# A change to a kernel

A Trainium2 kernel in raw Bass. Each change is traced through the code before it is run; then its result is given, and at the end why.

## The inputs

From the reference program:

~~~python
D_MODEL = 1024
BATCH = 1
SEQ = 256
DEPTH = 2
N_META = 16
EPS = 1e-6
SSD_D_INNER = 2 * D_MODEL
SSD_HEAD_DIM = 64
SSD_HEADS = SSD_D_INNER // SSD_HEAD_DIM
SSD_GROUPS = 8
SSD_HPG = SSD_HEADS // SSD_GROUPS
SSD_STATE = 128
SSD_CONV = 4
SSD_CHUNK = 128
SSD_CONV_DIM = SSD_D_INNER + 2 * SSD_GROUPS * SSD_STATE
SSD_IN_DIM = SSD_D_INNER + SSD_CONV_DIM + SSD_HEADS
MLA_HEADS = 16
MLA_NOPE = 64
MLA_ROPE = 32
MLA_V = 64
MLA_QK = MLA_NOPE + MLA_ROPE
MLA_Q_RANK = 384
MLA_KV_RANK = 256
MLA_IN_DIM = MLA_Q_RANK + MLA_KV_RANK + MLA_ROPE
ROPE_THETA = 10000.0
ATTN_BLOCK = 128
D_FF = 4 * D_MODEL
N_SSD_LAYERS = (DEPTH + 1) // 2
N_MLA_LAYERS = DEPTH // 2
N_MEM = 256
RMS_EPS = 1e-6
N_SUBNORMS = 6
ML_HEADS = 4
ML_QK_DIM = D_MODEL // 2 // ML_HEADS
ML_V_DIM = D_MODEL // ML_HEADS
ML_CHUNK = 64
ML_GATE_CAP = 15.0
ML_IN_WIDTH = 2 * ML_HEADS * ML_QK_DIM + 2 * D_MODEL + 2 * ML_HEADS
SB_HEADS = 16
SB_HEAD_DIM = D_MODEL // SB_HEADS
SB_BLOCK = 128
XA_HEADS = 4
def setup_inputs(seed=0):
    out = dict(first_inputs(seed))
    for name, value in second_inputs(seed + 1).items():
        if name != "x":
            out[name + "_2"] = value
    return out
def setup_inputs(seed=0):
    import zlib
    import numpy as np
    out = dict(_drawn_inputs(seed))
    spreads = {}
    factors = {'ssd_norm': 2.672,
     'mla_q_a_norm': 8.0,
     'mla_kv_a_norm': 8.0,
     'mla_q_norm': 8.0,
     'mla_k_norm': 8.0,
     'mem_norm_gain_2': 28.159,
     'ml_head_gain_2': 51.136,
     'norm_gains_2': 4.818}
    for name, (base, spread) in spreads.items():
        noise = np.random.default_rng([zlib.crc32(name.encode()), seed]).standard_normal(out[name].shape)
        drawn = base * np.exp(spread * noise) if base else spread * noise
        out[name] = __import__('jax').numpy.asarray(drawn.astype(out[name].dtype))
    for name, factor in factors.items():
        out[name] = (out[name] * factor).astype(out[name].dtype)
    return out
~~~

## The kernel

This version passes the check below. Parts that the changes do not touch are left out, as marked.

~~~python
from contextlib import ExitStack
import concourse.bass as bass
from concourse import mybir
ALU = mybir.AluOpType
ACT = mybir.ActivationFunctionType
AX = mybir.AxisListType
F32 = mybir.dt.float32
F32R = mybir.dt.float32r
T1 = 272
T2 = 256
NMETA = 16
TILES = [(0, 16), (16, 128), (144, 128)]
QUART = [(0, 6), (6, 6), (12, 5), (17, 5)]
COLS = {}
_at = 0
for _n, _w in [("eps", 1), ("one", 1), ("ident", 128), ("tri", 128), ("ntge", 128), ("nones", 128), ("ones", 128),
               ("m384", 384), ("s384", 384), ("n384", 384), ("msk2", 272), ("sel", 31),
               ("cos", 272), ("sin", 272), ("onerow", 256),
               ("lnmix", 16), ("lnmlp", 16), ("convw", 128), ("convb", 32), ("dtb", 1), ("alog", 1), ("ssdd", 16),
               ("ssdn", 16), ("qan", 3), ("kvan", 2), ("qn", 1), ("kn", 1), ("memn", 8), ("ng", 96), ("gatb", 1),
               ("hg", 8)]:
    COLS[_n] = (_at, _w)
    _at += _w
NCOL = _at
WSHAPE = {
    "dt": (1, 1, 8), "ssd": (1, 48, 8), "ssdo": (2, 8, 8),
    "up0": (1, 32, 8), "down0": (4, 8, 8), "up1": (1, 32, 8), "down1": (4, 8, 8),
    "mlain": (1, 6, 8), "wqb": (1, 16, 3), "wk": (1, 8, 2), "wv": (1, 8, 2), "mlao": (1, 8, 8),
    "gate": (1, 1, 8), "mlin": (1, 24, 8), "mlo": (1, 8, 8), "sbqkv": (1, 24, 8), "sbo": (1, 8, 8),
    "xq0": (1, 8, 8), "xkv0": (1, 16, 8), "xo0": (1, 8, 8), "xq1": (1, 8, 8), "xkv1": (1, 16, 8), "xo1": (1, 8, 8),
    "gu0": (1, 44, 8), "gu1": (1, 44, 8),
    "fd0_6": (2, 8, 6), "fd0_5": (2, 8, 5), "fd1_6": (2, 8, 6), "fd1_5": (2, 8, 5),
}
NRAW = 4
NWS = 4
LEAD = 3
LEAD_LO = 2
class Program:
    def __init__(self, sem):
        self.sem = sem
        self.queues = {e: [] for e in ("pe", "act", "dve", "pool", "sp")}
        self.seen = {e: {} for e in self.queues}
        self.stage("init")
    def stage(self, name):
        self.cur = {e: [self.sem(f"{e}_{name}"), 0] for e in ("pe", "act", "dve", "pool")}
    def do(self, e, fn, waits, inc=True):
        q = self.queues[e]
        seen = self.seen[e]
        for w in flat(waits):
            s, n = w
            if seen.get(s.name, 0) < n:
                seen[s.name] = n
                q.append(waiting(s, n))
        if not inc:
            q.append(fn)
            return None
        c = self.cur[e]
        c[1] += 1
        q.append(counting(fn, c[0]))
        return (c[0], c[1])
def waiting(s, n):
    return lambda eng: eng.wait_ge(s, n)
def counting(fn, s):
    return lambda eng: fn(eng).then_inc(s, 1)
def flat(ws):
    for w in ws:
        if w is None:
            continue
        if isinstance(w, list):
            yield from flat(w)
        else:
            yield w
class Slot:
    def __init__(self, ap):
        self.ap = ap
        self.free = []
        self.tok = None
class Ring:
    def __init__(self, aps):
        self.slots = [Slot(a) for a in aps]
        self.n = 0
    def next(self):
        s = self.slots[self.n % len(self.slots)]
        self.n += 1
        return s
def build_program(nc, cpack, xin, memin, W, out, plan, record):
    with ExitStack() as ctx:
        tag = "plan_" if plan is None else ""
        def sb(name, shape, dt=F32):
            return ctx.enter_context(nc.sbuf_tensor(tag + name, shape, dt))
        def sem(name):
            return ctx.enter_context(nc.semaphore(tag + name))
        P = Program(sem)
        cp = sb("cp", [128, NCOL])
        def cc(name, i=0, w=None, p0=0, p1=128):
            a, full = COLS[name]
            return cp[p0:p1, a + i:a + i + (full - i if w is None else w)]
        X = sb("X", [128, 8, T1])
        HNH = sb("HNH", [128, 8, T1], F32R)
        HNL = sb("HNL", [128, 8, T1], F32R)
        ASH = sb("ASH", [128, 16, T1], F32R)
        ASL = sb("ASL", [128, 16, T1], F32R)
        RAW = sb("RAW", [128, NRAW, 1024])
        WH = sb("WH", [128, NWS, 1024], F32R)
        WL = sb("WL", [128, NWS, 1024], F32R)
        SCR = sb("SCR", [128, 16128])
        Rbuf = sb("Rbuf", [128, 8, T1])
        SQ = sb("SQ", [128, 3, T1])
        TMP = sb("TMP", [128, 8, T1])
        banks = [ctx.enter_context(nc.psum_tensor(f"{tag}pb{i}", [128, 512], F32)) for i in range(8)]
# ... lines 111 to 119 left out
        def mm(o, l, r, start, stop, waits=(), inc=True, skip=False):
            return P.do("pe", lambda e: e.matmul(o, l, r, start=start, stop=stop, skip_group_check=skip), waits, inc)
        def tp(o, i, waits=(), inc=True):
            n = i.shape[0]
            idn = cc("ident", 0, n, 0, n)
            return P.do("pe", lambda e: e.transpose(o, i, idn), waits, inc)
        def act(o, i, f, waits=(), scale=1.0, bias=0.0, accum=None):
            if accum is None:
                return P.do("act", lambda e: e.activation(o, i, f, bias=bias, scale=scale), waits)
            return P.do("act", lambda e: e.activation(o, i, f, bias=bias, scale=scale, accum_out=accum), waits)
        def tt(eng, o, a, b, op, waits=()):
            return P.do(eng, lambda e: e.tensor_tensor(o, a, b, op), waits)
        def ts(eng, o, a, s1, op0, s2=None, op1=None, waits=()):
            if op1 is None:
                return P.do(eng, lambda e: e.tensor_scalar(o, a, s1, None, op0), waits)
            return P.do(eng, lambda e: e.tensor_scalar(o, a, s1, s2, op0, op1), waits)
        def stt(eng, o, a, s, b, op0, op1, waits=()):
            return P.do(eng, lambda e: e.scalar_tensor_tensor(out=o, in0=a, scalar=s, in1=b, op0=op0, op1=op1), waits)
        def copy(eng, o, a, waits=()):
            if eng == "act":
                return act(o, a, ACT.Copy, waits)
            return P.do(eng, lambda e: e.tensor_copy(o, a), waits)
        def recip(o, a, waits=()):
            return P.do("dve", lambda e: e.reciprocal(o, a), waits)
        def red(o, a, op, negate, waits=()):
            return P.do("dve", lambda e: e.tensor_reduce(o, a, AX.X, op, negate=negate), waits)
        def mset(eng, o, v, waits=()):
            return P.do(eng, lambda e: e.memset(o, v), waits)
        def bc(ap, n):
            return ap.unsqueeze(1).broadcast_to([ap.shape[0], n, ap.shape[1]])
        def bl(ap, n):
            return ap.unsqueeze(2).broadcast_to([ap.shape[0], ap.shape[1], n])
        s_in = [sem(f"s_in{i}") for i in range(3)]
        s_raw = [sem(f"s_raw{i}") for i in range(NRAW)]
        s_out = sem("s_out")
        def dma(o, i, s, waits=()):
            P.do("sp", lambda e: e.dma_start(o, i).then_inc(s, 16), waits, inc=False)
        dma(cp[:, :], cpack, s_in[0])
        dma(X[:, :, :], xin, s_in[1])
        t_cp = (s_in[0], 16)
        t_x = (s_in[1], 16)
        def tables(name):
            P.queues["act"].append(lambda e: e.preload_act_table_set(name))
        st = {"load": 0, "hi": 0, "lo": 0, "use": 0}
        hi_tok = {}
        split_tok = {}
        used_tok = {}
        def load(i):
            name, r, m = plan[i]
            kc = WSHAPE[name][2]
            w = [split_tok[i - NRAW]] if i >= NRAW else []
            dma(RAW[:, i % NRAW, 0:kc * 128], W[name][r, m], s_raw[i % NRAW], w)
        def high_part(i):
            n = WSHAPE[plan[i][0]][2] * 128
            raw = RAW[:, i % NRAW, 0:n]
            wh = WH[:, i % NWS, 0:n]
            t = act(wh, raw, ACT.Copy, [(s_raw[i % NRAW], 16 * (i // NRAW + 1)),
                                        used_tok[i - NWS] if i >= NWS else None])
            hi_tok[i] = t
        def low_part(i):
            n = WSHAPE[plan[i][0]][2] * 128
            raw = RAW[:, i % NRAW, 0:n]
            wh = WH[:, i % NWS, 0:n]
            wl = WL[:, i % NWS, 0:n]
            split_tok[i] = tt("dve", wl, raw, wh.bitcast(F32), ALU.subtract, [hi_tok[i]])
        def piece(name, r, m):
            i = st["use"]
            st["use"] += 1
            if record is not None:
                record.append((name, r, m))
                split_tok[i] = None
                return i
            assert plan[i] == (name, r, m)
            while st["hi"] < min(i + LEAD + 1, len(plan)) or st["lo"] < min(i + LEAD_LO + 1, len(plan)):
                while st["load"] < len(plan) and (st["load"] < NRAW or st["load"] - NRAW in split_tok):
                    load(st["load"])
                    st["load"] += 1
                if st["hi"] < min(i + LEAD + 1, len(plan)) and st["hi"] < st["load"]:
                    high_part(st["hi"])
                    st["hi"] += 1
                if st["lo"] < min(i + LEAD_LO + 1, st["hi"]):
                    low_part(st["lo"])
                    st["lo"] += 1
            return i
        def block(name, m, xs, T, rows=(0,)):
            b = dring.next()
            o = b.ap[:, 0:T]
            n = 0
            for r in rows:
                i = piece(name, r, m)
                kc = WSHAPE[name][2]
                for k in range(kc):
                    xh, xl, tx = xs[n]
                    w = [b.free if n == 0 else None, split_tok[i] if k == 0 else None, tx]
                    s = i % NWS
                    wh = WH[:, s, k * 128:(k + 1) * 128]
                    wl = WL[:, s, k * 128:(k + 1) * 128]
                    n += 1
                    mm(o, wh, xh, n == 1, False, w, inc=False)
                    mm(o, wh, xl, False, False, inc=False)
                    t = mm(o, wl, xh, False, n == len(xs), inc=(k == kc - 1))
                used_tok[i] = t
            b.tok = t
            return b
        def split_x(src, g, h, l, waits, lo_eng="dve"):
            if g is None:
                t = act(h, src, ACT.Copy, waits)
                return tt(lo_eng, l, src, h.bitcast(F32), ALU.subtract, [t] + list(waits))
            t = act(h, src, ACT.Copy, waits, scale=g)
            return stt(lo_eng, l, src, g, h.bitcast(F32), ALU.mult, ALU.subtract, [t] + list(waits))
        class Sums:
            def __init__(self, T):
                self.T, self.b, self.n, self.pend, self.tok = T, nring.next(), 0, None, None
            def feed(self, a, tok):
                q = SQring.next()
                p = a.shape[0]
                t = act(q.ap[0:p, 0:self.T], a, ACT.Square, [tok, q.free])
                self.flush(False)
                self.pend = (q, p, t)
            def flush(self, last):
                if self.pend:
                    q, p, t = self.pend
                    self.tok = mm(self.b.ap[:, 0:self.T], cc("ones", 0, 128, 0, p), q.ap[0:p, 0:self.T],
                                  self.n == 0, last, [t, self.b.free if self.n == 0 else None])
                    q.free = [self.tok]
                    self.n += 1
            def table(self, D, ring=Rring):
                self.flush(True)
                r = ring.next()
                ra = r.ap[:, 0:self.T]
                t = act(ra, self.b.ap[:, 0:self.T], ACT.Ln, [self.tok, r.free, t_cp], scale=1.0 / D, bias=cc("eps"))
                r.tok = act(ra, ra, ACT.Exp, [t], scale=-0.5)
                self.r, self.D = r, D
            def refined(self):
                r = self.r
                r.tok = newton(r.ap[:, 0:self.T], self.b.ap[:, 0:self.T], self.D, r.tok)
                self.b.free = [r.tok]
                return r
            def end(self, D, ring=Rring):
                self.table(D, ring)
                return self.refined()
        def inv_rms(chunks, D, T, ring=Rring):
            sums = Sums(T)
            for a, tok in chunks:
                sums.feed(a, tok)
            return sums.end(D, ring)
        def newton(r, ss, D, t, dst=None):
            w = tring.next()
            wa = w.ap[0:r.shape[0], 0:r.shape[1]]
            t = stt("dve", wa, ss, 1e-6 * D, r, ALU.add, ALU.mult, [t, w.free])
            t = stt("dve", wa, wa, -0.5 / D, r, ALU.mult, ALU.mult, [t])
            t = stt("dve", r if dst is None else dst, wa, 1.5, r, ALU.add, ALU.mult, [t])
            w.free = [t]
            return t
        xt = [t_x] * 8
        hn = {"free": []}
        class NormIn:
            def __init__(self, gname, gi, t0, T):
                self.g, self.t0, self.T, self.xs, self.sums = (gname, gi), t0, T, [], Sums(T)
            def feed(self, c):
                gname, gi = self.g
                x = X[:, c, self.t0:self.t0 + self.T]
                h, l = HNH[:, c, 0:self.T], HNL[:, c, 0:self.T]
                self.xs.append((h, l, split_x(x, cc(gname, gi * 8 + c, 1), h, l, [xt[c], t_cp, hn["free"]])))
                self.sums.feed(x, xt[c])
            def end(self):
                return self.xs, self.sums.end(1024, Lring)
        def half_tanh(u, T, tok):
            e = tring.next()
            return e, act(e.ap[:, 0:T], u, ACT.Tanh, [tok, e.free])
        def run(coros):
            for c in list(coros):
                if next(c, "end") == "end":
                    coros.remove(c)
        def finish(coros):
            while coros:
                run(coros)
        scr_free = [[]]
        P.stage("ssd")
        at = [0]
        def carve(*shape):
            n = 1
            for s in shape:
                n *= s
            a = SCR[:, at[0]:at[0] + n]
            at[0] += n
            assert at[0] <= 16128, at[0]
            if len(shape) == 2:
                return a.rearrange("p (a b) -> p a b", b=shape[1])
            if len(shape) == 3:
                return a.rearrange("p (a b c) -> p a b c", b=shape[1], c=shape[2])
            return a
        U = carve(2, T1 + 3)
        G6 = carve(2, 6, T1)
        YB = carve(2, 2, T1)
        dtT = carve(6, T1)
        dtk = carve(3, 32)
        adk = carve(3, 32)
        acs = carve(3, 32)
        dte = carve(2, 32)
        dec = carve(32)
        aex = carve(1)
        cbm = carve(2, 128)
        xdt = carve(2, 256)
        xdd = carve(256)
        btk = carve(2, 128)
        EE = carve(2, 512)
        CE = carve(512)
        STA = carve(2, 256)
        ni = NormIn("lnmix", 0, 0, T1)
        for c in range(8):
            ni.feed(c)
        xs, R = ni.end()
        Rt = R.ap[:, 0:T1]
        t_pad = mset("pool", U[:, :, 0:3], 0.0)
        t_pad = ts("pool", cc("convw"), cc("convw"), 0.5, ALU.mult, waits=[t_cp])
        t_pad = ts("pool", cc("convb"), cc("convb"), 0.5, ALU.mult)
        b = block("dt", 0, xs, T1)
        u = dtT[0:32, 0, :]
        t = tt("dve", u, b.ap[0:32, 0:T1], Rt[0:32, :], ALU.mult, [b.tok, R.tok])
        b.free = [t]
        t = ts("dve", u, u, cc("dtb", 0, 1, 0, 32), ALU.add, waits=[t, t_cp])
        t = act(dtT[0:32, 1, :], u, ACT.Abs, [t])
        t = act(dtT[0:32, 1, :], dtT[0:32, 1, :], ACT.Exp, [t], scale=-1.0)
        t1 = act(dtT[0:32, 2, :], dtT[0:32, 1, :], ACT.Ln, [t], bias=cc("one", 0, 1, 0, 32))
        t2 = ts("dve", dtT[0:32, 3, :], dtT[0:32, 1, :], 1.0, ALU.add, waits=[t])
        t3 = stt("dve", dtT[0:32, 4, :], dtT[0:32, 3, :], -1.0, dtT[0:32, 1, :], ALU.add, ALU.subtract, [t2, t1])
        t4 = recip(dtT[0:32, 3, :], dtT[0:32, 3, :], [t3])
        t5 = tt("dve", dtT[0:32, 4, :], dtT[0:32, 4, :], dtT[0:32, 3, :], ALU.mult, [t4])
        t6 = stt("dve", dtT[0:32, 2, :], u, 0.0, dtT[0:32, 2, :], ALU.max, ALU.add, [t1, t5])
        t_dt = tt("dve", dtT[0:32, 0, :], dtT[0:32, 2, :], dtT[0:32, 4, :], ALU.subtract, [t6])
        t_ae = act(aex[0:32, :], cc("alog", 0, 1, 0, 32), ACT.Exp, [t_cp])
        t_adt = ts("dve", dtT[0:32, 5, :], dtT[0:32, 0, :], aex[0:32, 0:1], ALU.mult, -1.0, ALU.mult,
                   [t_dt, t_ae])
        def dt_core():
            b = aring.next()
            for i, (o, L) in enumerate(TILES):
                tp(b.ap[0:L, 64 * i:64 * i + 32], dtT[0:32, 0, o:o + L], [t_adt, b.free], inc=False)
                t = tp(b.ap[0:L, 64 * i + 32:64 * i + 64], dtT[0:32, 5, o:o + L])
            for i, (o, L) in enumerate(TILES):
                copy("dve", dtk[0:L, i, :], b.ap[0:L, 64 * i:64 * i + 32], [t])
                t_k = copy("dve", adk[0:L, i, :], b.ap[0:L, 64 * i + 32:64 * i + 64])
            b.free = [t_k]
            yield
            b = aring.next()
            for i, (o, L) in enumerate(TILES):
                mm(b.ap[0:L, 64 * i:64 * i + 32], cc("tri", 0, L, 0, L), adk[0:L, i, :], True, True,
                   [t_k, b.free], inc=False)
                t = mm(b.ap[:, 64 * i + 32:64 * i + 64], cc("ones", 0, 128, 0, L), adk[0:L, i, :], True, True)
            for i, (o, L) in enumerate(TILES):
                t2 = copy("dve", acs[0:L, i, :], b.ap[0:L, 64 * i:64 * i + 32], [t])
                if i < 2:
                    t2 = tt("dve", dte[0:L, i, :], b.ap[0:L, 64 * i + 32:64 * i + 64], acs[0:L, i, :],
                            ALU.subtract, [t2])
                    t3 = act(dte[0:L, i, :], dte[0:L, i, :], ACT.Exp, [t2])
            t4 = act(dec[:, :], b.ap[:, 96:128], ACT.Exp, [t, t2])
            b.free = [t4, t2]
            dtd["tok"] = [t2, t3, t4, t_k]
        dtd = {"tok": None}
        gfree = [[], []]
        yfree = [[], []]
        ufree = [[], []]
        nU = [0]
        s_free = {"cbm": [[], []], "xdt": [[], []], "xdd": [], "btk": [[], []], "EE": [[], []], "CE": [],
                  "STA": [[], []]}
        def silu_to(dst, u, T, tok, w):
            e, t = half_tanh(u, T, tok)
            t = stt("dve", dst, e.ap[:, 0:T], 1.0, u, ALU.add, ALU.mult, [t, w])
            e.free = [t]
            return t
        late = []
        def conv_block(ch, b, dst, w):
            j = nU[0] % 2
            nU[0] += 1
            t = tt("dve", U[:, j, 3:3 + T1], b.ap[:, 0:T1], Rt, ALU.mult, [b.tok, R.tok, ufree[j], t_pad])
            b.free = [t]
            v = tring.next()
            va = v.ap[:, 0:T1]
            t = ts("dve", va, U[:, j, 3:3 + T1], cc("convw", 96 + ch, 1), ALU.mult, cc("convb", ch, 1), ALU.add,
                   [t, v.free])
            for k in range(3):
                t = stt("dve", va, U[:, j, k:k + T1], cc("convw", 32 * k + ch, 1), va, ALU.mult, ALU.add, [t])
            ufree[j] = [t]
            return v, t
        def ssd_core(g, G, gtok, s):
            y = YB[:, s]
            ytok = [None, None]
            sttok = None
            prep = {}
            def prepare(i):
                o, L = TILES[i]
                q = i % 2
                b = aring.next()
                mm(b.ap[0:L, 0:L], G[:, 2, o:o + L], G[:, 3, o:o + L], True, True, [b.free, gtok[2], gtok[3]],
                   inc=False)
                tp(b.ap[0:L, 128:256], G[:, 0, o:o + L], [gtok[0]], inc=False)
                t = tp(b.ap[0:L, 256:384], G[:, 1, o:o + L], [gtok[1]])
                if i < 2:
                    t = tp(b.ap[0:L, 384:512], G[:, 2, o:o + L])
                a = aring.next()
                for h in range(4):
                    ta = mm(a.ap[:, 128 * h:128 * h + L],
                            adk[0:L, i, 4 * g + h:4 * g + h + 1].broadcast_to([L, 128]),
                            cc("tri", 0, L, 0, L), True, True, [a.free, dtd["tok"]], inc=(h == 3))
                t1 = tt("dve", cbm[0:L, q, 0:L], b.ap[0:L, 0:L], cc("tri", 0, L, 0, L), ALU.mult,
                        [t, s_free["cbm"][q]])
                xd = xdt[0:L, q, :].rearrange("p (h d) -> p h d", h=4)
                t2 = tt("dve", xd, b.ap[0:L, 128:384].rearrange("p (h d) -> p h d", h=4),
                        bl(dtk[0:L, i, 4 * g:4 * g + 4], 64), ALU.mult, [s_free["xdt"][q], dtd["tok"]])
                t3 = None
                if i < 2:
                    t3 = copy("dve", btk[0:L, i, :], b.ap[0:L, 384:512], [s_free["btk"][i]])
                    t3b = tt("dve", xdd[0:L, :].rearrange("p (h d) -> p h d", h=4), xd,
                             bl(dte[0:L, i, 4 * g:4 * g + 4], 64), ALU.mult, [t2, s_free["xdd"]])
                    t3 = [t3, t3b]
                b.free = [t3, t2]
                tce = None
                A4 = a.ap[:, :].rearrange("p (h l) -> p h l", h=4)
                if i:
                    te = act(CE[:, :], a.ap[:, :], ACT.Exp, [ta, s_free["CE"]])
                    tce = tt("pool", CE[:, :].rearrange("p (h l) -> p h l", h=4),
                             CE[:, :].rearrange("p (h l) -> p h l", h=4), bc(G[:, 3, o:o + L], 4), ALU.mult,
                             [te])
                    ta = te
                E4 = EE[:, q, :].rearrange("p (h l) -> p h l", h=4)
                for h in range(4):
                    td = ts("dve", E4[0:L, h, 0:L], A4[0:L, h, 0:L], acs[0:L, i, 4 * g + h:4 * g + h + 1],
                            ALU.subtract, 0.0, ALU.min, [ta, s_free["EE"][q]])
                a.free = [td, ta]
                te = act(E4[0:L, :, 0:L], E4[0:L, :, 0:L], ACT.Exp, [td])
                prep[i] = [te, t2, t3, tce, t1]
            def weigh(i):
                o, L = TILES[i]
                q = i % 2
                E4 = EE[:, q, :].rearrange("p (h l) -> p h l", h=4)
                tm = tt("dve", E4[0:L, :, 0:L], E4[0:L, :, 0:L], bc(cbm[0:L, q, 0:L], 4), ALU.mult,
                        [prep[i][0], prep[i][4]])
                s_free["cbm"][q] = [tm]
                prep[i][0] = tm
            def apply(i):
                o, L = TILES[i]
                q = i % 2
                tm, t2, t3, tce, _ = prep[i]
                yb = aring.next()
                E4 = EE[:, q, :].rearrange("p (h l) -> p h l", h=4)
                for h in range(4):
                    o_ = yb.ap[64 * (h % 2):64 * (h % 2) + 64, 128 * (h // 2):128 * (h // 2) + L]
                    t = mm(o_, xdt[0:L, q, 64 * h:64 * h + 64], E4[0:L, h, 0:L], True, i == 0,
                           [yb.free, tm, t2], inc=(h == 3 and i == 0))
                    if i:
                        t = mm(o_, STA[:, i - 1, 64 * h:64 * h + 64], CE[:, 128 * h:128 * h + 128], False, True,
                               [sttok, tce], inc=(h == 3))
                s_free["EE"][q] = [t]
                s_free["xdt"][q] = [t]
                if i:
                    s_free["CE"] = [t]
                    s_free["STA"][i - 1] = [t]
                sbk = ts_ = None
                if i < 2:
                    sbk = aring.next()
                    ts_ = mm(sbk.ap[:, 0:256], btk[0:L, i, :], xdd[0:L, :], True, True, [sbk.free, t3])
                    s_free["xdd"] = [ts_]
                    s_free["btk"][i] = [ts_]
                prep[i] = (yb, t, sbk, ts_)
            def take(i):
                nonlocal sttok
                o, L = TILES[i]
                yb, t, sbk, ts_ = prep[i]
                for c in range(2):
                    ty = stt("dve", y[:, c, o:o + L], G[:, c, o:o + L], cc("ssdd", 2 * g + c, 1),
                             yb.ap[:, 128 * c:128 * c + L], ALU.mult, ALU.add, [t, yfree[s]])
                    ytok[c] = ty
                yb.free = [ty]
                if i < 2:
                    if i == 0:
                        sttok = copy("dve", STA[:, 0, :], sbk.ap[:, 0:256], [ts_, s_free["STA"][0]])
                    else:
                        v = STA[:, 1, :].rearrange("p (h d) -> p h d", h=4)
                        tv = tt("dve", v, STA[:, 0, :].rearrange("p (h d) -> p h d", h=4),
                                bl(dec[:, 4 * g:4 * g + 4], 64), ALU.mult, [s_free["STA"][1], dtd["tok"]])
                        sttok = tt("dve", STA[:, 1, :], STA[:, 1, :], sbk.ap[:, 0:256], ALU.add, [tv, ts_])
                        s_free["STA"][0] = [s_free["STA"][0], tv]
                    sbk.free = [sttok]
            yield
            prepare(0)
            yield
            weigh(0)
            yield
            apply(0)
            prepare(1)
            yield
            take(0)
            weigh(1)
            yield
            apply(1)
            yield
            take(1)
            yield
            prepare(2)
            yield
            weigh(2)
            yield
            apply(2)
            yield
            take(2)
            t = tt("dve", y[:, :, :], y[:, :, :], G[:, 4:6, :], ALU.mult, [ytok, gtok[4], gtok[5]])
            gfree[s] = [t]
            yield
            sums = Sums(T1)
            for c in range(2):
                sums.feed(y[:, c, :], t)
            yield
            sums.table(256)
            yield
            r = sums.refined()
            for c in range(2):
                v = tring.next()
                tv = tt("dve", v.ap[:, 0:T1], y[:, c, :], r.ap[:, 0:T1], ALU.mult, [r.tok, v.free])
                ca = 2 * g + c
                t2 = split_x(v.ap[:, 0:T1], cc("ssdn", ca, 1), ASH[:, ca, 0:T1], ASL[:, ca, 0:T1],
                             [tv, as_free[ca]])
                v.free = [t2]
                as_tok[ca] = t2
            r.free = [tv]
            yfree[s] = [tv]
        as_tok = [None] * 16
        def silu_end(v, e, te, dst, w, gtok, j):
            gtok[j] = stt("dve", dst, e.ap[:, 0:T1], 1.0, v.ap[:, 0:T1], ALU.add, ALU.mult, [te, w])
            e.free = v.free = [gtok[j]]
        coros = [dt_core()]
        run(coros)
        for g in range(8):
            s = g % 2
            G = G6[:, s]
            gtok = [None] * 6
            for j in range(6):
                run(coros)
                b = block("ssd", 6 * g + j, xs, T1)
                if j < 4:
                    ch = 2 * g + j if j < 2 else (16 + g if j == 2 else 24 + g)
                    v, t = conv_block(ch, b, G[:, j, :], gfree[s])
                else:
                    v = tring.next()
                    t = stt("dve", v.ap[:, 0:T1], b.ap[:, 0:T1], 0.5, Rt, ALU.mult, ALU.mult, [b.tok, v.free])
                    b.free = [t]
                e, te = half_tanh(v.ap[:, 0:T1], T1, t)
                if late:
                    silu_end(*late.pop())
                late.append((v, e, te, G[:, j, :], gfree[s], gtok, j))
                hn["free"] = [b.tok]
                run(coros)
            coros.append(ssd_core(g, G, gtok, s))
        silu_end(*late.pop())
        R.free = [gtok[5]]
        def down_to_x(name, xs, T, t0, rows=(0,), scale=None, ni=None):
            for m in range(8):
                b = block(name, m, xs, T, rows)
                d = X[:, m, t0:t0 + T]
                if scale is None:
                    t = tt("dve", d, d, b.ap[:, 0:T], ALU.add, [b.tok, xt[m]])
                    b.free = [t]
                else:
                    v = tring.next()
                    t = tt("dve", v.ap[:, 0:T], b.ap[:, 0:T], scale.ap[:, 0:T], ALU.mult, [b.tok, v.free, scale.tok])
                    b.free = [t]
                    scale.free = [t]
                    t = tt("pool", d, d, v.ap[:, 0:T], ALU.add, [t, xt[m]])
                    v.free = [t]
                xt[m] = t
                if ni:
                    ni.feed(m)
            return b.tok
        finish(coros)
        ax = [(ASH[:, c, 0:T1], ASL[:, c, 0:T1], as_tok[c]) for c in range(16)]
        ni = NormIn("lnmlp", 0, 0, T1)
        t = down_to_x("ssdo", ax, T1, 0, rows=(0, 1), ni=ni)
        for c in range(16):
            as_free[c] = [t]
        def mlp(layer, ni, nxt):
            P.stage(f"mlp{layer}")
            xs, R = ni.end()
            R2 = Lring.next()
            R2.tok = tt("dve", R2.ap[:, 0:T1], R.ap[:, 0:T1], R.ap[:, 0:T1], ALU.mult, [R.tok, R2.free])
            R.free = [R2.tok]
            toks = [None] * 16
            def up(q):
                for j in range(8):
                    b = block(f"up{layer}", 8 * q + j, xs, T1)
                    c = (q % 2) * 8 + j
                    v = tring.next()
                    va = v.ap[:, 0:T1]
                    t = act(va, b.ap[:, 0:T1], ACT.Relu, [b.tok, v.free])
                    b.free = [t]
                    t = tt("pool", va, va, va, ALU.mult, [t])
                    toks[c] = split_x(va, None, ASH[:, c, 0:T1], ASL[:, c, 0:T1], [t, as_free[c]])
                    v.free = [toks[c]]
                hn["free"] = [b.tok]
            def down(q, ni=None):
                ax = [(ASH[:, c, 0:T1], ASL[:, c, 0:T1], toks[c]) for c in range((q % 2) * 8, (q % 2) * 8 + 8)]
                t = down_to_x(f"down{layer}", ax, T1, 0, rows=(q,), scale=R2, ni=ni)
                for c in range((q % 2) * 8, (q % 2) * 8 + 8):
                    as_free[c] = [t]
            up(0)
            up(1)
            down(0)
            up(2)
            down(1)
            up(3)
            down(2)
            ni = NormIn(*nxt)
            down(3, ni)
            return ni
        ni = mlp(0, ni, ("lnmix", 1, 0, T1))
# ... lines 633 to 642 left out
        Qt = carve(3, T1)
        xs, R = ni.end()
        Rt = R.ap[:, 0:T1]
        qtok = []
        for j in range(6):
            b = block("mlain", j, xs, T1)
            if j < 5:
                t = tt("dve", ql[:, j, :], b.ap[:, 0:T1], Rt, ALU.mult, [b.tok, R.tok])
                qtok.append(t)
            else:
                t_kpe = tt("dve", kpr[64:128, 0, :], b.ap[64:128, 0:T1], Rt[64:128, :], ALU.mult, [b.tok, R.tok])
# ... lines 654 to 656 left out
        R.free = [t]
        lx = []
        for j in range(5):
            g = cc("qan", j, 1) if j < 3 else cc("kvan", j - 3, 1)
            t = split_x(ql[:, j, :], g, ASH[:, j, 0:T1], ASL[:, j, 0:T1], [qtok[j], as_free[j]])
            lx.append((ASH[:, j, 0:T1], ASL[:, j, 0:T1], t))
        Rkv = inv_rms([(ql[:, j, :], qtok[j]) for j in range(3, 5)], 256, T1, Lring)
        def column_sums(b, c, q, p, first, last, waits, inc):
            for i, o in enumerate((0, 16, 144)):
                t = mm(b.ap[:, c + i:c + i + 1], q[0:p, o:o + 128], cc("ones", 0, 1, 0, p), first, last,
                       waits, inc=inc and i == 2)
            return t
        RC = carve(16)
        qs = []
        for j in range(3):
            q = SQring.next()
            t = act(q.ap[:, 0:T1], ql[:, j, :], ACT.Square, [qtok[j], q.free])
            qs.append((q, t))
        b = aring.next()
        for i, o in enumerate((0, 16, 144)):
            for j in range(3):
                q, t = qs[j]
                t = mm(b.ap[:, i:i + 1], q.ap[:, o:o + 128], cc("ones", 0, 1), j == 0, j == 2, [t, b.free])
                q.free = [t]
        t = act(RC[:, 0:3], b.ap[:, 0:3], ACT.Ln, [t], scale=1.0 / 384, bias=cc("eps"))
        t = act(RC[:, 0:3], RC[:, 0:3], ACT.Exp, [t], scale=-0.5)
        t = newton(RC[:, 0:3], b.ap[:, 0:3], 384, t)
        b.free = [t]
        t_rc = tt("dve", RC[:, 3:6], RC[:, 0:3], RC[:, 0:3], ALU.mult, [t])
        t_ksq = act(kpr[64:96, 1, :], kpr[64:96, 0, :], ACT.Square, [t_kpe])
        t = ts("dve", kpr[64:128, 0, :], kpr[64:128, 0, :], cc("kn", 0, 1, 64, 128), ALU.mult, waits=[t_ksq])
        v = tring.next()
        t3 = tt("dve", v.ap[64:96, 0:T1], kpr[96:128, 0, :], cc("sin", 0, T1, 96, 128), ALU.mult, [t, v.free])
        t4 = tt("dve", kpr[64:96, 0, :], kpr[64:96, 0, :], cc("cos", 0, T1, 64, 96), ALU.mult, [t])
        t_kpr = tt("dve", kpr[64:96, 0, :], kpr[64:96, 0, :], v.ap[64:96, 0:T1], ALU.add, [t3, t4])
        v.free = [t_kpr]
        ktok = [None] * 16
        vfree = [[], []]
        vtok = []
        def v_core(c, s, tv):
            b = aring.next()
            for i, (o, L) in enumerate(TILES):
                t = tp(b.ap[0:L, 128 * i:128 * i + 128], vT[:, s, o:o + L], [tv, b.free], inc=(i == 2))
            vfree[s] = [t]
            for i, (o, L) in enumerate(TILES):
                t2 = copy("dve", vtk[0:L, i, 128 * c:128 * c + 128], b.ap[0:L, 128 * i:128 * i + 128], [t])
            b.free = [t2]
            vtok.append(t2)
            yield
        ksum = {}
        def k_core(h, t_n):
            q = SQring.next()
            t = act(q.ap[0:64, 0:T1], Kt[0:64, h, :], ACT.Square, [t_n, q.free])
            yield
            if h == 0:
                ksum["b"] = nring.next()
                mm(ksum["b"].ap[0:16, 0:T1], cc("ones", 0, 16, 64, 96), kpr[64:96, 1, :], True, False,
                   [t_ksq, ksum["b"].free], inc=False)
            t = mm(ksum["b"].ap[0:16, 0:T1], cc("sel", 15 - h, 16, 0, 64), q.ap[0:64, 0:T1], False, h == 15, [t])
            q.free = [t]
            ksum["t"] = t
        coros = []
# ... lines 719 to 725 left out
        for c in range(8):
            b = block("wk", c, lx[3:5], T1)
            for e in range(2):
                tn = tt("dve", Kt[0:64, 2 * c + e, :], b.ap[64 * e:64 * e + 64, 0:T1],
                        Rkv.ap[64 * e:64 * e + 64, 0:T1], ALU.mult, [b.tok, Rkv.tok])
                run(coros)
                coros.append(k_core(2 * c + e, tn))
            b.free = [tn]
        Rkv.free = [tn]
        finish(coros)
        RK = carve(T1)
        b = ksum["b"]
        t = act(RK[0:16, :], b.ap[0:16, 0:T1], ACT.Ln, [ksum["t"]], scale=1.0 / 96, bias=cc("eps", 0, 1, 0, 16))
        t = act(RK[0:16, :], RK[0:16, :], ACT.Exp, [t], scale=-0.5)
        t_rk = newton(RK[0:16, :], b.ap[0:16, 0:T1], 96, t)
        b.free = [t_rk]
        SC = 96 ** -0.5
# ... lines 743 to 745 left out
        PB = TMP
        obank = {}
        SS = carve(2, 432)
        PT = carve(2, 656)
        MX = carve(2, 12)
        sfree = [[], []]
        pfree = [[], []]
        RH = carve(3, 16)
        def q_core(h, s, bq, tq):
            u = h % 3
            Q = Qt[:, u, :]
# ... lines 757 to 786 left out
            K = Kt[:, h, :]
# ... lines 788 to 793 left out
            S = SS[:, s, :]
            M = MX[:, s, :]
# ... lines 796 to 810 left out
            for n, Lq, c0, w, bk, k0, msk in segs:
                t = recip(M[0:Lq, 8 + n:9 + n], M[0:Lq, 4 + n:5 + n], [te[n]])
                t = ts("dve", S[0:Lq, c0:c0 + w], S[0:Lq, c0:c0 + w], M[0:Lq, 8 + n:9 + n], ALU.mult, waits=[t])
            yield
            b0 = aring.next()
# ... lines 816 to 823 left out
            T_ = PT[:, s, :]
# ... lines 825 to 846 left out
        def step(h):
            if 0 <= h < 16:
                next(heads[h], None)
# ... lines 850 to 863 left out
        ni = NormIn("lnmlp", 1, 0, T1)
# ... lines 865 to 868 left out
        Y = carve(8, T2)
        MR = carve(8, T2)
        MX2 = sb("MX2", [128, 16])
        RM = sb("RM", [128, T2])
        KM = carve(8, T2)
        VM = SCR[:, at[0]:at[0] + 2048].rearrange("p (i d) -> p i d", i=2)
# ... lines 875 to 880 left out
        ni = mlp(1, ni, ("ng", 0, NMETA, T2))
        def post(name, ax, gi, nxt, filler=()):
            toks = []
            sums = Sums(T2)
            for m in range(8):
                b = block(name, m, ax, T2)
                t = copy("dve", Y[:, m, :], b.ap[:, 0:T2], [b.tok, yf["free"]])
                b.free = [t]
                toks.append(t)
                sums.feed(Y[:, m, :], t)
            return b.tok, post_norm(toks, sums, gi, nxt, filler)
# ... lines 892 to 913 left out
        def transposed(src, tsrc, dst, wfree, eng="dve"):
            b = aring.next()
            tp(b.ap[:, 0:128], src[:, 0:128], [tsrc, b.free], inc=False)
            t = tp(b.ap[:, 128:256], src[:, 128:256])
            t2 = copy(eng, dst, b.ap[:, 0:256].rearrange("p (i d) -> p i d", i=2), [t, wfree])
            b.free = [t2]
            return t, t2
# ... lines 921 to 924 left out
        def mem_split():
            mx.clear()
            for c in range(8):
                tok = split_x(MR[:, c, :], cc("memn", c, 1), ASH[:, 8 + c, 0:T2], ASL[:, 8 + c, 0:T2],
                              [t_mem, as_free[8 + c]])
                mx.append((ASH[:, 8 + c, 0:T2], ASL[:, 8 + c, 0:T2], tok))
        def k_block(layer, m):
            def f():
                b = block(f"xkv{layer}", m, mx, T2)
                ktk[m] = tt("dve", KM[:, m, :], b.ap[:, 0:T2], RM[:, :], ALU.mult, [b.tok, t_rm, kvf["free"]])
                b.free = [ktk[m]]
                for c in range(8, 16):
                    as_free[c] = [b.tok]
            return f
        def v_end():
            v, c = vpend.pop()
            t, t2 = transposed(v.ap[:, 0:T2], v.tok, VM[:, :, 128 * c:128 * c + 128], kvf["free"])
            v.free = [t]
            vtk4[c] = t2
        def v_block(layer, c):
            def f():
                b = block(f"xkv{layer}", 8 + c, mx, T2)
                v = tring.next()
                v.tok = tt("dve", v.ap[:, 0:T2], b.ap[:, 0:T2], RM[:, :], ALU.mult, [b.tok, v.free, t_rm])
                b.free = [v.tok]
                if vpend:
                    v_end()
                vpend.append((v, c))
                for k in range(8, 16):
                    as_free[k] = [b.tok]
            return f
        def cross(layer, ni, filler, nxt):
# ... lines 957 to 963 left out
            QX = carve(2, 2, T2)
            S = carve(2, 2, T2)
            PT = carve(2, 2, T2)
# ... lines 967 to 970 left out
            def core(h, s, tq):
# ... lines 972 to 978 left out
                M = MX2[:, 8 * s:8 * s + 8]
                t1 = red(M[:, 0:2], ba.ap[:, :].rearrange("p (i m) -> p i m", i=2), ALU.max, True, [t, sf[s]])
                t1 = ts("dve", M[:, 2:4], M[:, 0:2], 1.0 / 16, ALU.mult, waits=[t1])
                for i in range(2):
                    t2 = act(S[:, s, i, :], ba.ap[:, 256 * i:256 * i + 256], ACT.Exp, [t1, sf[s]], scale=1.0 / 16,
# ... lines 984 to 986 left out
                for i in range(2):
                    t4 = ts("dve", S[:, s, i, :], S[:, s, i, :], M[:, 6 + i:7 + i], ALU.mult, waits=[t3])
                yield
                bt = aring.next()
# ... lines 991 to 1085 left out
        KQ = carve(2, 2, T2)
# ... lines 1087 to 1091 left out
        SO = carve(2, 2, T2)
        HH = carve(2, 2, T2)
        xs, R = ni.end()
        Rm = inv_rms([(MR[:, c, :], t_mem) for c in range(8)], 1024, T2)
        t_rm = copy("dve", RM[:, :], Rm.ap[:, 0:T2], [Rm.tok])
        Rm.free = [t_rm]
# ... lines 1098 to 1101 left out
        b.free = [t]
        t = ts("dve", g[0][0:64, :], g[0][0:64, :], cc("gatb", 0, 1, 0, 64), ALU.add, waits=[t])
        t = act(g[0][0:64, :], g[0][0:64, :], ACT.Tanh, [t], scale=1.0 / 15)
        t = ts("dve", g[0][0:64, :], g[0][0:64, :], 15.0, ALU.mult, waits=[t])
        t = copy("dve", g[1][0:4, :], g[0][32:36, :], [t])
        t1 = act(g[2][0:4, :], g[1][0:4, :], ACT.Abs, [t])
# ... lines 1108 to 1116 left out
        def gate_core():
            b = aring.next()
            tp(b.ap[:, 0:4], g[2][0:4, 0:128], [t_w, b.free], inc=False)
            t = tp(b.ap[:, 4:8], g[2][0:4, 128:256])
            wkd["t"] = copy("dve", wk[:, :, :], b.ap[:, 0:8].rearrange("p (i h) -> p i h", i=2), [t])
            b.free = [wkd["t"]]
            yield
# ... lines 1124 to 1131 left out
        def ml_core(h, s, tkq, tvs, tso):
# ... lines 1133 to 1136 left out
            E = E3[:, s, :]
# ... lines 1138 to 1164 left out
            B = EBm[:, s, :]
# ... lines 1166 to 1171 left out
            H = HH[:, s]
# ... lines 1173 to 1194 left out
        coros = [gate_core()]
# ... lines 1196 to 1235 left out
        ax = [(ASH[:, c, 0:T2], ASL[:, c, 0:T2], mtok[c]) for c in range(8)]
        t, ni = post("mlo", ax, 1, ("ng", 2, NMETA, T2), fill)
        for c in range(8):
            as_free[c] = [t]
        ni = cross(0, ni, [k_block(1, m) for m in range(8)], ("ng", 4, NMETA, T2))
        ni = ffn(0, ni, ("ng", 6, NMETA, T2))
# ... lines 1242 to 1244 left out
        QK = carve(2, 2, T2)
# ... lines 1246 to 1249 left out
        xs, R = ni.end()
# ... lines 1251 to 1257 left out
        def sb_core(c, s, tqk, tv):
# ... lines 1259 to 1271 left out
            for e in range(2):
                z, t = zs[e]
                L = Ls[:, e, :]
# ... lines 1275 to 1282 left out
            for e in range(2):
                z, t = zs[e]
                L = Ls[:, e, :]
# ... lines 1286 to 1305 left out
        coros = []
# ... lines 1307 to 1324 left out
        R.free = [t]
# ... lines 1326 to 1329 left out
        ax = [(ASH[:, c, 0:T2], ASL[:, c, 0:T2], stok[c]) for c in range(8)]
        t, ni = post("sbo", ax, 7, ("ng", 8, NMETA, T2), fill)
        for c in range(8):
            as_free[c] = [t]
        ni = cross(1, ni, (), ("ng", 10, NMETA, T2))
        ffn(1, ni, None)
        for c in range(8):
            dma(out[:, c, :], X[:, c, NMETA:T1], s_out, [xt[c]])
        P.queues["sp"].append(lambda e: e.wait_ge(s_out, 128))
        if record is not None:
            return
# ... lines 1341 to 1343 left out
        def _(e):
            for f in P.queues["sp"]:
                f(e)
        @block_.tensor
        def _(e):
            for f in P.queues["pe"]:
                f(e)
        @block_.scalar
        def _(e):
            for f in P.queues["act"]:
                f(e)
        @block_.vector
        def _(e):
            for f in P.queues["dve"]:
                f(e)
        @block_.gpsimd
        def _(e):
            for f in P.queues["pool"]:
                f(e)
def make_plan(nc, ap_cpack, ap_x, ap_mem, W, out):
    record = []
    build_program(nc, ap_cpack, ap_x, ap_mem, W, out, None, record)
    return record
def kernel(**inputs):
# ... lines 1368 to 1371 left out
    def lay(w, r, kc):
        m = w.shape[1] // 128
        return np.ascontiguousarray(
            w.reshape(r, kc, 128, m, 128).transpose(0, 3, 2, 1, 4)).reshape(r, m, 128, kc * 128)
    def padded(w, m, at=0):
        o = np.zeros((w.shape[0], m), np.float32)
        o[:, at:at + w.shape[1]] = w
        return o
# ... lines 1380 to 1425 left out
    C = np.zeros((128, NCOL), np.float32)
    def put(name, a, i=0, p0=0):
        c = COLS[name][0] + i
        C[p0:p0 + a.shape[0], c:c + a.shape[1]] = a
    def colm(v):
        return v.reshape(-1, 128).T
# ... lines 1432 to 1480 left out
    def feat(a):
        return np.ascontiguousarray(a.T.reshape(8, 128, a.shape[0]).transpose(1, 0, 2))
# ... lines 1483 to 1488 left out
    ap = {n: nc.dram_tensor(n, list(a.shape), mybir.dt.float32, kind="ExternalInput").ap() for n, a in arrays.items()}
    out = nc.dram_tensor("out_0", [128, 8, T2], mybir.dt.float32, kind="ExternalOutput").ap()
    W = {n: ap["in_w_" + n] for n in arr}
# ... lines 1492 to 1497 left out
~~~

## The check

Each version is built for the chip and then run in the instruction-level simulator with its race detector on. The run must end, and the outputs must be finite and agree with the reference within bounds. A version can fail by a data race, a semaphore race, a deadlock, NaN or inf, wrong values, a read of memory that it has not written, or a refusal by the build. The simulator fills memory that was never written with NaN and refuses most reads of bytes that still belong to an earlier tile. The race detector takes semaphore waits and drains, with what follows from them, as order. Queue order serves between TensorE's matmuls and transposes, except in the row-tile case below; on another engine it does not order a compute instruction's write after an earlier compute instruction's read, whatever the distance. It also counts as data races, when nothing orders them, two engines on one PSUM bank and 32-partition quadrant, reads included; two matmuls from different row tiles of one tiling mode into one bank and quadrant; and two Pool instructions in which different Q7 cores both read or both write the same 16 partitions, the cores being counted from each operand's start partition. A wait on an engine's compute instruction covers its earlier compute instructions. Most reads of SBUF or PSUM bytes last written under another tensor's name are refused, padding included.

## Change 1, to the kernel above

~~~diff
--- before.py
+++ after.py
@@ -35,6 +35,7 @@
 NWS = 4
 LEAD = 3
 LEAD_LO = 2
+REST = 5
 class Program:
     def __init__(self, sem):
         self.sem = sem
@@ -321,7 +322,7 @@
         aex = carve(1)
         cbm = carve(2, 128)
         xdt = carve(2, 256)
-        xdd = carve(256)
+        xdd = carve(2, 256)
         btk = carve(2, 128)
         EE = carve(2, 512)
         CE = carve(512)
@@ -380,7 +381,7 @@
         yfree = [[], []]
         ufree = [[], []]
         nU = [0]
-        s_free = {"cbm": [[], []], "xdt": [[], []], "xdd": [], "btk": [[], []], "EE": [[], []], "CE": [],
+        s_free = {"cbm": [[], []], "xdt": [[], []], "xdd": [[], []], "btk": [[], []], "EE": [[], []], "CE": [],
                   "STA": [[], []]}
         def silu_to(dst, u, T, tok, w):
             e, t = half_tanh(u, T, tok)
@@ -395,8 +396,10 @@
             b.free = [t]
             v = tring.next()
             va = v.ap[:, 0:T1]
-            t = ts("dve", va, U[:, j, 3:3 + T1], cc("convw", 96 + ch, 1), ALU.mult, cc("convb", ch, 1), ALU.add,
-                   [t, v.free])
+            t = act(va, U[:, j, 3:3 + T1], ACT.Identity, [t, v.free], scale=cc("convw", 96 + ch, 1),
+                    bias=cc("convb", ch, 1))
+            if late:
+                silu_end(*late.pop())
             for k in range(3):
                 t = stt("dve", va, U[:, j, k:k + T1], cc("convw", 32 * k + ch, 1), va, ALU.mult, ALU.add, [t])
             ufree[j] = [t]
@@ -429,8 +432,8 @@
                 t3 = None
                 if i < 2:
                     t3 = copy("dve", btk[0:L, i, :], b.ap[0:L, 384:512], [s_free["btk"][i]])
-                    t3b = tt("dve", xdd[0:L, :].rearrange("p (h d) -> p h d", h=4), xd,
-                             bl(dte[0:L, i, 4 * g:4 * g + 4], 64), ALU.mult, [t2, s_free["xdd"]])
+                    t3b = tt("dve", xdd[0:L, i, :].rearrange("p (h d) -> p h d", h=4), xd,
+                             bl(dte[0:L, i, 4 * g:4 * g + 4], 64), ALU.mult, [t2, s_free["xdd"][i]])
                     t3 = [t3, t3b]
                 b.free = [t3, t2]
                 tce = None
@@ -443,10 +446,10 @@
                     ta = te
                 E4 = EE[:, q, :].rearrange("p (h l) -> p h l", h=4)
                 for h in range(4):
-                    td = ts("dve", E4[0:L, h, 0:L], A4[0:L, h, 0:L], acs[0:L, i, 4 * g + h:4 * g + h + 1],
-                            ALU.subtract, 0.0, ALU.min, [ta, s_free["EE"][q]])
-                a.free = [td, ta]
-                te = act(E4[0:L, :, 0:L], E4[0:L, :, 0:L], ACT.Exp, [td])
+                    td = act(E4[0:L, h, 0:L], A4[0:L, h, 0:L], ACT.Relu, [ta, s_free["EE"][q]], scale=-1.0,
+                             bias=acs[0:L, i, 4 * g + h:4 * g + h + 1])
+                a.free = [td]
+                te = act(E4[0:L, :, 0:L], E4[0:L, :, 0:L], ACT.Exp, [td], scale=-1.0)
                 prep[i] = [te, t2, t3, tce, t1]
             def weigh(i):
                 o, L = TILES[i]
@@ -477,8 +480,8 @@
                 sbk = ts_ = None
                 if i < 2:
                     sbk = aring.next()
-                    ts_ = mm(sbk.ap[:, 0:256], btk[0:L, i, :], xdd[0:L, :], True, True, [sbk.free, t3])
-                    s_free["xdd"] = [ts_]
+                    ts_ = mm(sbk.ap[:, 0:256], btk[0:L, i, :], xdd[0:L, i, :], True, True, [sbk.free, t3])
+                    s_free["xdd"][i] = [ts_]
                     s_free["btk"][i] = [ts_]
                 prep[i] = (yb, t, sbk, ts_)
             def take(i):
@@ -500,24 +503,27 @@
                         sttok = tt("dve", STA[:, 1, :], STA[:, 1, :], sbk.ap[:, 0:256], ALU.add, [tv, ts_])
                         s_free["STA"][0] = [s_free["STA"][0], tv]
                     sbk.free = [sttok]
-            yield
             prepare(0)
             yield
+            yield
             weigh(0)
+            prepare(1)
             yield
             apply(0)
-            prepare(1)
             yield
             take(0)
             weigh(1)
             yield
+            yield
             apply(1)
             yield
             take(1)
             yield
             prepare(2)
             yield
+            yield
             weigh(2)
+            yield
             yield
             apply(2)
             yield
@@ -530,7 +536,8 @@
                 sums.feed(y[:, c, :], t)
             yield
             sums.table(256)
-            yield
+            for _ in range(REST):
+                yield
             r = sums.refined()
             for c in range(2):
                 v = tring.next()
@@ -567,12 +574,15 @@
                     silu_end(*late.pop())
                 late.append((v, e, te, G[:, j, :], gfree[s], gtok, j))
                 hn["free"] = [b.tok]
+                if j == 4:
+                    coros.append(ssd_core(g, G, gtok, s))
                 run(coros)
-            coros.append(ssd_core(g, G, gtok, s))
         silu_end(*late.pop())
         R.free = [gtok[5]]
-        def down_to_x(name, xs, T, t0, rows=(0,), scale=None, ni=None):
+        def down_to_x(name, xs, T, t0, rows=(0,), scale=None, ni=None, between=None):
             for m in range(8):
+                if between:
+                    between()
                 b = block(name, m, xs, T, rows)
                 d = X[:, m, t0:t0 + T]
                 if scale is None:
@@ -589,10 +599,12 @@
                 if ni:
                     ni.feed(m)
             return b.tok
+        ax = [(ASH[:, c, 0:T1], ASL[:, c, 0:T1], as_tok[c]) for c in range(8)]
+        t = down_to_x("ssdo", ax, T1, 0, rows=(0,), between=lambda: (run(coros), run(coros)))
         finish(coros)
-        ax = [(ASH[:, c, 0:T1], ASL[:, c, 0:T1], as_tok[c]) for c in range(16)]
+        ax = [(ASH[:, c, 0:T1], ASL[:, c, 0:T1], as_tok[c]) for c in range(8, 16)]
         ni = NormIn("lnmlp", 0, 0, T1)
-        t = down_to_x("ssdo", ax, T1, 0, rows=(0, 1), ni=ni)
+        t = down_to_x("ssdo", ax, T1, 0, rows=(1,), ni=ni)
         for c in range(16):
             as_free[c] = [t]
         def mlp(layer, ni, nxt):
~~~

### Trace

1. Hunks in order.
 - `REST = 5`: new constant.
 - `xdd` grows to `carve(2, 256)`, and `s_free["xdd"]` to two lists.
 - `conv_block`: the first tap moves from DVE to ACT Identity with per-partition scale and bias, and the late `silu_end` is emitted inside it.
 - `prepare`: `xdd[0:L, i, :]`; the subtract/min on DVE becomes ACT Relu and Exp with scale -1; `a.free = [td]`.
 - `apply`: `xdd` indexed by i.
 - Core schedule: `prepare(1)` before `apply(0)`, yields moved and added, REST yields after `sums.table`.
 - Main loop: the core is appended at j == 4.
 - `down_to_x`: `between`; ssdo split into rows 0 (chunks 0 to 7) and rows 1 (chunks 8 to 15).

2. Space and names. SCR words: 550+3264+1088+1632+288+64+32+1+256+512+512+256+1024+512+512 = 10503, under 16128. `xdd[0:L, i, :]` is [L, 256], and the h=4 view holds. `silu_end` and `late` are bound before the first call of `conv_block`.

3. conv_block on ACT. Does ACT read halved `convw`/`convb`? The DVE write of U waits `t_pad`, which is the last of the three Pool instructions, and ACT waits that DVE token, so the Pool writes are covered. Scale and bias are [128,1] operands of 0.5·w and 0.5·b, the form `scale * in + bias` that the Trainium skill gives in "ScalarE: Activation LUTs". Can DVE overwrite U[j] under the ACT read? `ufree[j]` is the last stt; the first stt waits the ACT token. Closed. The slot `va` is written with `v.free`, now waited on by ACT.

4. Late pop. g=0, j=0: late is empty. j=1: `conv_block` emits j=0's silu and the loop's `if late` finds nothing. j=4 takes the else branch, so the loop pops j=3; then j=4 is appended to late and the core is appended. Are gtok[0..3] tokens when `prepare(0)` runs at once? gtok[3] was set in that same trip, so yes. j=5 pops j=4. The j=5 silu is emitted in g+1's j=0 `conv_block`, or after the loop for g=7. tring: a silu popped in `conv_block` releases its v and e before that trip's own e is taken.

5. Advances of a core: 1 prepare 0; 2 idle; 3 weigh 0, prepare 1; 4 apply 0; 5 take 0, weigh 1; 6 idle; 7 apply 1; 8 take 1; 9 prepare 2; 10 idle; 11 weigh 2; 12 idle; 13 apply 2; 14 take 2 and gfree; 15 feeds; 16 table; 17 to 20 idle; 21 refined. Core g makes 3 advances in its own group and 12 in the next, so core g+1 runs 12 behind.

6. G reuse. Group g+2's j=0 captures `gfree[s]` after advance 16 of core g; gfree is set at 14. gtok[5] of g exists since g+1's j=0, before advance 14. For g=7, advance 3 is the last before the closing `silu_end`. PE reads of G are waited for by DVE through t1 and t2, and the Pool read of G[:,3] goes through `tce`, the apply matmul and `take`, all before the gfree token. Closed.

7. YB reuse. Core g sets `yfree[s]` at 21, which falls at the end of g+2's j=2; core g+2 first takes at its advance 5, after its j=4. Its token waits `r.tok`, downstream of the squares. Closed.

8. Shared buffers between cores. At the crossing run, the list order gives core g `apply(2)`, then core g+1 `prepare(0)`. `apply(2)` has just set EE[0], xdt[0] and CE frees, and cbm[0] was freed at 11. `prepare(1)` of g+1 writes EE[1], xdt[1], cbm[1], CE: EE[1] and xdt[1] were freed at 7, CE at 13. Within a core, `prepare(1)` before `apply(0)` touches only index 1 plus CE, which `apply(0)` does not read. `prepare(2)` at 9 follows `apply(0)` at 4 and `apply(1)` at 7. xdd[i] and btk[i] both use i, freed by `ts_`. xdt is also read by DVE t3b: the PE token freeing it waits `tm`, a later DVE instruction, so t3b is covered. STA[0] is freed by `apply(1)` and tv; STA[1] by `apply(2)`.

9. aring. Its size is in lines left out. A bank's `free` must be set before the ring comes round. The old order issued yb, sbk, b, a before `take(0)`, so a ring under 4 would already reuse yb. The new worst stretch is yb (advance 13 of g), b, a, then `take(2)` at 14: three. Within a core, yb and sbk are taken at 4 and released at 5. Shorter than before, so closed.

10. Relu form. Exp(-Relu(acs - A)) = exp(min(A - acs, 0)), the old value. Does ACT order its read of acs? `ta` comes from PE after `dtd["tok"]`, whose DVE token t2 covers acs; for i > 0 ta is the ACT Exp of that bank, itself after PE. For i=0 only 16 columns per head are read, all written. `a.free = [td]` covers the earlier CE Exp on the same engine, and no DVE access of bank a remains. The Exp waits td, covering the four Relu writes. Signs and operands are legal for ACT on PSUM.

11. Sums held longer. The nring bank and Rring slot are held from 15/16 to 21; the next core asks at 27 of this count. The SQ slot left pending at 15 is flushed at 16, and the first ssdo pass has no `ni`, so nothing else takes SQ slots then. Closed.

12. Split ssdo. After the loop core 6 is at 15 and core 7 at 3, so as_tok[0..7] (groups 0 to 3) are set. The 8 trips give 16 advances: core 7 reaches 19 and `finish` completes it before `ax` for 8..15 is built. `block` with rows=(0,) has 8 entries, n ends at 8 = len(xs), stop is set; rows=(1,) restarts with a start flag and reads W[1, m]. The record pass runs the same code, so the plan matches. X[m] is added to twice, the second waiting `xt[m]`, and `ni.feed` occurs only after the second. as_free gets the last PE token, which covers the first pass. Cores 4 to 7 write ASH chunks 8 to 15 while chunks 0 to 7 are read.

13. Deadlock? Every compute wait names a token already emitted, so emission order is a valid order; the weight stream still needs used_tok[i-1] at LEAD 3 with NWS 4, set by the previous block.

14. Weighing. No fault is met in the printed lines. The riskiest new access is ACT reading U and the halved taps, closed by the DVE tt waiting `t_pad` and by `ufree[j]` after the stt chain; next is `prepare(0)` at j == 4, closed by the pop of j=3. Residual doubt sits with ring sizes in the omitted lines. Forecast: it passes.

Verdict before the run: it passes the check (chance of passing: 90 in 100).

### Result

The version passed the check.

## Why change 1 passed

A near version produced NaN or inf:

~~~text
NonfiniteError: dt.float32@pb5_set+384:[[512, 128], [1, 128]]_acted has 2683 nonfinite elements, 16.375732421875%
~~~

From that version to this one:

~~~diff
--- before.py
+++ after.py
@@ -317,5 +317,5 @@
         dtk = carve(3, 32)
         adk = carve(3, 32)
-        nacs = carve(3, 32)
+        acs = carve(3, 32)
         dte = carve(2, 32)
         dec = carve(32)
@@ -369,8 +369,8 @@
                 t = mm(b.ap[:, 64 * i + 32:64 * i + 64], cc("ones", 0, 128, 0, L), adk[0:L, i, :], True, True)
             for i, (o, L) in enumerate(TILES):
-                t2 = ts("dve", nacs[0:L, i, :], b.ap[0:L, 64 * i:64 * i + 32], -1.0, ALU.mult, waits=[t])
+                t2 = copy("dve", acs[0:L, i, :], b.ap[0:L, 64 * i:64 * i + 32], [t])
                 if i < 2:
-                    t2 = tt("dve", dte[0:L, i, :], b.ap[0:L, 64 * i + 32:64 * i + 64], nacs[0:L, i, :],
-                            ALU.add, [t2])
+                    t2 = tt("dve", dte[0:L, i, :], b.ap[0:L, 64 * i + 32:64 * i + 64], acs[0:L, i, :],
+                            ALU.subtract, [t2])
                     t3 = act(dte[0:L, i, :], dte[0:L, i, :], ACT.Exp, [t2])
             t4 = act(dec[:, :], b.ap[:, 96:128], ACT.Exp, [t, t2])
@@ -447,7 +447,8 @@
                 E4 = EE[:, q, :].rearrange("p (h l) -> p h l", h=4)
                 for h in range(4):
-                    te = act(E4[0:L, h, 0:L], A4[0:L, h, 0:L], ACT.Exp, [ta, s_free["EE"][q]],
-                             bias=nacs[0:L, i, 4 * g + h:4 * g + h + 1])
-                a.free = [te]
+                    td = act(E4[0:L, h, 0:L], A4[0:L, h, 0:L], ACT.Relu, [ta, s_free["EE"][q]], scale=-1.0,
+                             bias=acs[0:L, i, 4 * g + h:4 * g + h + 1])
+                a.free = [td]
+                te = act(E4[0:L, :, 0:L], E4[0:L, :, 0:L], ACT.Exp, [td], scale=-1.0)
                 prep[i] = [te, t2, t3, tce, t1]
             def weigh(i):
@@ -455,6 +456,6 @@
                 q = i % 2
                 E4 = EE[:, q, :].rearrange("p (h l) -> p h l", h=4)
-                tm = stt("dve", E4[0:L, :, 0:L], E4[0:L, :, 0:L], 1.0, bc(cbm[0:L, q, 0:L], 4), ALU.min, ALU.mult,
-                         [prep[i][0], prep[i][4]])
+                tm = tt("dve", E4[0:L, :, 0:L], E4[0:L, :, 0:L], bc(cbm[0:L, q, 0:L], 4), ALU.mult,
+                        [prep[i][0], prep[i][4]])
                 s_free["cbm"][q] = [tm]
                 prep[i][0] = tm
~~~

The place that could most easily break is the decay exponent. `A4` holds the running sum along the columns and `acs` the one per partition. Each step of `adk` is negative, because `t_adt` multiplies by -1.0. Where the column precedes the partition, A - acs is therefore positive and can be large. `cbm` masks those entries only later, in `weigh`.

The passing version keeps `ACT.Relu` with `scale=-1.0` and bias `acs`, which gives max(acs - A, 0). `ACT.Exp` with `scale=-1.0` then never sees a positive exponent, so its result is at most 1. This equals the old `ALU.subtract, 0.0, ALU.min` followed by Exp.

The near version took `ACT.Exp` of A - acs directly and applied `ALU.min` with 1.0 only in `weigh`, after the overflow. Its message names `pb5` at +384, 128 partitions by 128 columns. That is the h=3 slice of an L=128 tile, so i is 1 or 2; the CE Exp would cover 512 columns. 2683 of 16384 is the printed 16.3757%. The simulator refuses the activation's result itself, so the later min comes too late. That the values are inf from overflow follows from the code; the message says only nonfinite. Whether the late min would give right values on a chip is not run. The deciding rule is the message's finiteness check.

The trace in hindsight. Step 10 decided it: it shows the new form equals exp(min(A - acs, 0)), though it does not name overflow, and step 14 ranks the U read as riskiest instead. One statement is false. Step 12: "Cores 4 to 7 write ASH chunks 8 to 15 while chunks 0 to 7 are read". By step 5's own count core 5 has 3 + 12 + 12 = 27 advances when the loop ends, past 21, and core 4 more; only cores 6 and 7 are still being emitted in the first `ssdo` pass, and of these only core 6 reaches 21 there and writes its chunks, 12 and 13. The conclusion stands. The SCR sum 10503, the advance counts and 3 + 16 = 19 recount correctly. Steps 9 and 11 partly rest on ring sizes left out; the pass settles that doubt for the simulator.

To carry over. When a clamp around an exponential of masked differences moves between engines or instructions, check that the exponent is still bounded before the Exp, since a min or mask applied afterwards does not keep the Exp's own output finite.
